# A change to a kernel

A Trainium2 kernel in raw Bass. Each change is traced through the code before it is run; then its result is given, and at the end why.

## The inputs

From the reference program:

~~~python
D_MODEL = 1024
BATCH = 1
SEQ = 256
DEPTH = 1
N_HEADS = 16
HEAD_DIM = 64
ATTN_W = N_HEADS * HEAD_DIM
Q_BLOCK = 128
LRU_W = D_MODEL
N_LRU_BLOCKS = 16
LRU_BLOCK = LRU_W // N_LRU_BLOCKS
CONV_W = 4
LRU_C = 8.0
N_BRANCHES = 2
IN_COLS = 3 * ATTN_W + N_HEADS + 2 * LRU_W + N_BRANCHES * D_MODEL
SPLITS = (ATTN_W, 2 * ATTN_W, 3 * ATTN_W, 3 * ATTN_W + N_HEADS,
          3 * ATTN_W + N_HEADS + LRU_W, 3 * ATTN_W + N_HEADS + 2 * LRU_W)
N_EXPERTS = 32
TOP_K = 4
D_EXPERT = D_MODEL
SWIGLU_ALPHA = 1.702
SWIGLU_LIMIT = 7.0
EXPERT_BLOCK = 256
RMS_EPS = 1e-6
kernel_name = "hybrid_fox_rglru_moe_block"
_drawn_inputs = setup_inputs
def setup_inputs(seed: int = 0) -> dict:
    key = jax.random.key(seed)
    ks = jax.random.split(key, 24)
    L, D, E, I = DEPTH, D_MODEL, N_EXPERTS, D_EXPERT
    nrm = lambda k, shape, s: jax.random.normal(k, shape, jnp.float32) * s
    u = jax.random.uniform(ks[9], (L, LRU_W), jnp.float32, 0.9, 0.999)
    p = u ** (1.0 / LRU_C)
    return {
        "x": nrm(ks[0], (BATCH, SEQ, D), 1.0),
        "norm1_scale": 1.0 + nrm(ks[1], (L, D), 0.02),
        "w_in": nrm(ks[2], (L, D, IN_COLS), D ** -0.5),
        "f_bias": 2.0 + nrm(ks[3], (L, N_HEADS), 0.5),
        "gate_bias": nrm(ks[4], (L, N_BRANCHES * D), 0.02),
        "conv_w": nrm(ks[5], (L, CONV_W, LRU_W), CONV_W ** -0.5),
        "conv_b": nrm(ks[6], (L, LRU_W), 0.02),
        "rg_wa": nrm(ks[7], (L, N_LRU_BLOCKS, LRU_BLOCK, LRU_BLOCK), LRU_BLOCK ** -0.5),
        "rg_ba": nrm(ks[8], (L, N_LRU_BLOCKS, LRU_BLOCK), 0.02),
        "rg_wx": nrm(ks[10], (L, N_LRU_BLOCKS, LRU_BLOCK, LRU_BLOCK), LRU_BLOCK ** -0.5),
        "rg_bx": nrm(ks[11], (L, N_LRU_BLOCKS, LRU_BLOCK), 0.02),
        "rg_lambda": jnp.log(p / (1.0 - p)),
        "w_attn_proj": nrm(ks[12], (L, ATTN_W, D), ATTN_W ** -0.5),
        "w_rec_proj": nrm(ks[13], (L, LRU_W, D), LRU_W ** -0.5),
        "w_out": nrm(ks[14], (L, D, D), D ** -0.5),
        "norm2_scale": 1.0 + nrm(ks[15], (L, D), 0.02),
        "router_w": nrm(ks[16], (L, D, E), D ** -0.5),
        "router_b": nrm(ks[17], (L, E), 0.01),
        "moe_w1": nrm(ks[18], (L, E, D, 2 * I), D ** -0.5),
        "moe_b1": nrm(ks[19], (L, E, 2 * I), 0.02),
        "moe_w2": nrm(ks[20], (L, E, I, D), I ** -0.5),
        "moe_b2": nrm(ks[21], (L, E, D), 0.02),
        "final_norm_scale": 1.0 + nrm(ks[22], (D,), 0.02),
    }
def setup_inputs(seed=0):
    import zlib
    import numpy as np
    out = dict(_drawn_inputs(seed))
    spreads = {}
    factors = {'gate_bias': 10.237,
     'rg_ba': 15.421,
     'rg_bx': 10.443,
     'moe_b1': 5.281,
     'moe_b2': 6.088,
     'final_norm_scale': 22.706}
    for name, (base, spread) in spreads.items():
        noise = np.random.default_rng([zlib.crc32(name.encode()), seed]).standard_normal(out[name].shape)
        drawn = base * np.exp(spread * noise) if base else spread * noise
        out[name] = __import__('jax').numpy.asarray(drawn.astype(out[name].dtype))
    for name, factor in factors.items():
        out[name] = (out[name] * factor).astype(out[name].dtype)
    return out
~~~

## The kernel

This version passes the check below. Parts that the changes do not touch are left out, as marked.

~~~python
import concourse.bass as bass
from concourse import mybir
from contextlib import ExitStack
fp32 = mybir.dt.float32
fp32r = mybir.dt.float32r
i32 = mybir.dt.int32
u32 = mybir.dt.uint32
ALU = mybir.AluOpType
ACT = mybir.ActivationFunctionType
AXX = mybir.AxisListType.X
P = 128
T = 256
TT = T // P
D = 1024
DC = D // P
HEADS = 16
DH = 64
PAIRS = HEADS // 2
CONV = 4
E = 32
TOPK = 4
EP = E // 2
CAP = 64
# ... lines 24 to 29 left out
NEG = -1.0e30
NOT_HERE = -1000.0
GELU_A = 0.044715
GELU_C = 0.7978845608028654
NB = 512
R = 6
SLOT = 4096
# ... lines 37 to 43 stand in the diff
Y0 = X0 + D
G0 = Y0 + D
CH_X, CH_Q, CH_K, CH_V, CH_Y, CH_G, CH_AP, CH_RP, CH_O = 0, 2, 4, 6, 8, 10, 14, 16, 18
MIX_CHUNKS = 20
# ... lines 48 to 54 stand in the diff
G0_PAIR, G1_PAIR = 5, 4
G0_ROUND, G1_ROUND = 1 + EP * G0_PAIR + 2, 1 + EP * G1_PAIR + 2
def build(nc, x, norm1_scale, w_in, f_bias, gate_bias, conv_w, conv_b, rg_wa, rg_ba, rg_wx, rg_bx,
          rg_lambda, w_attn_proj, w_rec_proj, w_out, norm2_scale, router_w, router_b,
          moe_w1, moe_b1, moe_w2, moe_b2, final_norm_scale, out):
    ctx = ExitStack()
    with ctx:
        def sb(name, shape, dt=fp32):
            return ctx.enter_context(nc.sbuf_tensor(name, shape, dt))
        def sem(name):
            return ctx.enter_context(nc.semaphore(name))
        def place(name, before_, shape):
            with ExitStack() as held:
                if before_:
                    held.enter_context(nc.sbuf_tensor(name + "_before", [P, before_], fp32))
                return held.enter_context(nc.sbuf_tensor(name, shape, fp32r))
# ... lines 71 to 73 left out
        ring = sb("ring", [P, R, SLOT])
        ROW = 2048
# ... lines 76 to 82 left out
        arena = sb("arena", [P, 12, ROW])
        def row(n):
            return arena[:, n, :]
# ... lines 86 to 89 left out
        xs = by_token(row(0))
# ... lines 91 to 110 left out
        xn2 = by_token(row(2))
        xn2T = by_chan(row(1))
        yS = row(1)[:, 0:1024]
# ... lines 114 to 123 left out
        selGT = r6[:, 512:768].rearrange("p (t s) -> p t s", t=TT)
# ... lines 125 to 129 left out
        posm = r6[:, 1472:1544].rearrange("p (t e) -> p t e", t=TT)
        top8 = r6[:, 1544:1560].rearrange("p (t k) -> p t k", t=TT)
        idx8 = r6[:, 1560:1576].rearrange("p (t k) -> p t k", t=TT).bitcast(u32)
# ... lines 133 to 174 stand in the diff
        full = [sem(f"full{i}") for i in range(4)]
        free = [sem(f"free{i}") for i in range(4)]
        pv_full, f_full, gates_full, scores_full = sem("pv_full"), sem("f_full"), sem("gates_full"), sem("scores_full")
        pt_full, o_full = sem("pt_full"), sem("o_full")
        logits_full, pos_full = sem("logits_full"), sem("pos_full")
        b1_used, hidden_full, y_full = sem("b1_used"), sem("hidden_full"), sem("y_full")
        g_full = [sem("g0_full"), sem("g1_full")]
        act_step = sem("act_step")
        xnH_ready, high, recH_ready, mergedH_ready = sem("xnH_ready"), sem("high"), sem("recH_ready"), sem("mergedH_ready")
# ... lines 184 to 190 stand in the diff
        ms_ready, xn_ready, pvT_ready, sp_ready = sem("ms_ready"), sem("xn_ready"), sem("pvT_ready"), sem("sp_ready")
        negc_ready, xc_ready, lru_m, h_ready = sem("negc_ready"), sem("xc_ready"), sem("lru_m"), sem("h_ready")
        scores_read, negmx_ready, probs_ready = sem("scores_read"), sem("negmx_ready"), sem("probs_ready")
        gelu_lin, rec_ready = sem("gelu_lin"), sem("rec_ready")
        mask_ready, rounds_ready = sem("mask_ready"), sem("rounds_ready")
        scatter_empty = sem("scatter_empty")
# ... lines 197 to 203 stand in the diff
        def wait_mix_chunk_used(eng, n):
            b, before_ = use(U_O + 2 + n - CH_O if n >= CH_O else U_X + 2 * n + 1)
            eng.wait_ge(full[b], before_ + 1)
        def wait_mix_half_used(eng, n, h):
            if CH_V <= n < CH_V + 2:
                wait_mix_chunk_used(eng, n)
            else:
                b, before_ = use(U_X + 2 * n + h)
                eng.wait_ge(full[b], before_ + 1)
        def chunk(n):
            return ring[:, n % RAW, :].rearrange("p (k n) -> p k n", k=DC)
        def w_high(n):
# ... lines 216 to 221 stand in the diff
        def split_low(eng, engine, u, done):
            eng.wait_ge(high, u + 1)
            n, c = u // 2, half_cols(u)
            engine.tensor_tensor(w_low(n)[:, :, c], chunk(n)[:, :, c], w_high(n)[:, :, c], ALU.subtract) \
                  .then_inc(done, 1)
        def further_rounds(eng, body):
            eng.wait_ge(rounds_ready, 1)
# ... lines 229 to 234 left out
        def _(sp_):
# ... lines 236 to 239 left out
            def rows(first, count, src):
# ... lines 241 to 255 left out
            for first, col, count in ((CH_X, X0, 2), (CH_Q, Q0, 2), (CH_K, K0, 2), (CH_V, V0, 2),
# ... lines 257 to 259 left out
                if first == CH_X:
                    sp_.wait_ge(wbd_zero, 1)
                    for g, w in enumerate((rg_wa, rg_wx)):
                        for b in range(2):
                            sp_.dma_start(wbd[b * 64:(b + 1) * 64, g, :, b * 64:(b + 1) * 64],
                                          w[0].rearrange("(c b) i j -> b i c j", b=2)[b]).then_inc(wbd_in, 16)
            for first, w in ((CH_AP, w_attn_proj), (CH_RP, w_rec_proj), (CH_O, w_out)):
# ... lines 267 to 281 stand in the diff
                if j < W1_CHUNKS - 1:
                    sp_.wait_ge(w1_used, g * (W1_CHUNKS - 1) + (j + 1))
                elif j == W1_CHUNKS - 1:
                    sp_.wait_ge(hidden_full, g * 4 + 4)
                elif j < PAIR_CHUNKS - 1:
# ... lines 287 to 324 stand in the diff
            def link(ins):
                step[0] += 1
                ins.then_inc(pool_step, 1)
                pool.wait_ge(pool_step, step[0])
            pl = nc.gpsimd
            link(pl.memset(ident[:], 0.0))
            pl.affine_select(out=ident[:], in_=ident[:], compare_op=ALU.not_equal, fill=1.0, base=0,
# ... lines 332 to 337 stand in the diff
            for j in (0, 2):
                pl.affine_select(out=causal[:, j, :], in_=causal[:, j, :], compare_op=ALU.is_ge,
                                 fill=NEG, base=0, pattern=[[-1, P]], channel_multiplier=1) \
                  .then_inc(consts_ready, 1)
            pl.iota(slot_no[:], pattern=[[1, CAP]], base=0, channel_multiplier=0,
                    allow_small_or_imprecise_dtypes=True).then_inc(consts_ready, 1)
            pl.iota(expert_no[:], pattern=[[1, E]], base=0, channel_multiplier=0,
                    allow_small_or_imprecise_dtypes=True).then_inc(consts_ready, 1)
# ... lines 346 to 356 stand in the diff
            def gelu_arg_out(n):
                c = slice(2 * n, 2 * n + 2)
                b, before_ = use(U_Y + n)
                pool.wait_ge(free[b], before_ + 1)
                pool.wait_ge(h_ready, DC)
                pl.tensor_tensor(gtmp[:, c, :], yT[:, c, :], yT[:, c, :], ALU.mult).then_inc(gelu_sq, 1)
                pool.wait_ge(gelu_lin, n + 1)
                pl.tensor_tensor(gtmp[:, c, :], gtmp[:, c, :], yT[:, c, :], ALU.mult).then_inc(gelu_arg, 1)
# ... lines 365 to 376 left out
            def gate_round(r):
                with pool.Fori(0, EP) as i:
                    g = pool.snap(i + r * EP)
                    for j in range(2):
                        c = slice(j * NB, (j + 1) * NB)
                        pool.wait_ge(sig_ready, g * 2 + (j + 1))
                        pool.wait_ge(act_ready, g * 2 + 1)
                        pl.tensor_tensor(gated[:, c], glu[:, c], sig[:, c], ALU.mult) \
# ... lines 385 to 390 stand in the diff
            def split(u):
                pe.wait_ge(low_odd if u % 2 else low_even, u // 2 + 1)
            def mm3(out_, stationary, moving, start, stop):
                mm(out_, stationary[0], moving[0], start=start, stop=False)
                mm(out_, stationary[0], moving[1], start=False, stop=False)
                return mm(out_, stationary[1], moving[0], start=False, stop=stop)
            xn_parts = (xnH, xnL)
            pe.wait_ge(ident_ready, 1)
# ... lines 399 to 458 left out
            for n in range(4):
                half, t = n // 2, n % 2
# ... lines 461 to 468 left out
            def scores(p):
                if p == 0:
                    pe.wait_ge(negc_ready, 1)
                    for n in range(4):
                        pe.wait_ge(free[use(U_K + n)[0]], use(U_K + n)[1] + 1)
                else:
# ... lines 475 to 481 stand in the diff
                        rows = slice(DH * a, DH * (a + 1))
                        last = mm(bank[4 + a][:, t * P:t * P + (t + 1) * P], qT[rows, p, t * P:(t + 1) * P],
                                  kT[rows, p, 0:(t + 1) * P], start=False, stop=(t == 0))
# ... lines 485 to 493 left out
            def values(p, a):
                h = 2 * p + a
                rows = slice(DH * a, DH * (a + 1))
# ... lines 497 to 546 left out
            for n in range(4):
                t, half = n // 2, n % 2
                b, before_ = use(U_O + n)
                if n == 3:
                    transposed2(0)
                for h in range(2):
                    split(2 * (CH_O + half) + h)
# ... lines 554 to 564 stand in the diff
            pe.wait_ge(mask_ready, 2)
            mm(bank[7][:, E:2 * E], before[:], mask[:, 1, :], start=False, stop=True)
            mm(bank[7][:, 2 * E:3 * E], ones[:], mask[:, 0, :], start=True, stop=False)
            mm(bank[7][:, 2 * E:3 * E], ones[:], mask[:, 1, :], start=False, stop=True).then_inc(pos_full, 1)
            def gather(number):
                pe.wait_ge(sel_ready, number)
                for j in range(2):
                    for c in range(4):
                        for t in range(TT):
                            last = mm(G[j][:, c * P:(c + 1) * P],
# ... lines 575 to 585 stand in the diff
                if not isinstance(r, int):
                    pe.wait_ge(g_free[0], u0)
                    pe.wait_ge(g_free[1], u1)
                gather(r * (EP + 1) + 1)
                with pe.Fori(0, EP) as i:
# ... lines 591 to 609 stand in the diff
                                s = slice(e * CAP, (e + 1) * CAP)
                                last = mm(H[b][s, :], xgT[:, k, s], w[:, e, b * NB:(b + 1) * NB],
                                          start=False, stop=(k == W1_CHUNKS - 1))
                            if k == W1_CHUNKS - 1:
                                last.then_inc(hidden_full, 1)
# ... lines 615 to 624 stand in the diff
                        last = tr(G[0][:, t * P:(t + 1) * P], selG[:, t, :], ident[:])
                    last.then_inc(g_full[0], 1)
                    for j in range(2):
                        pe.wait_ge(act_ready, g * 2 + (j + 2))
                        if j == 0:
                            pe.wait_ge(g_free[1], a1 + 3)
                        else:
                            pe.wait_ge(g_free[0], a0 + 4)
                        for c in range(4):
                            last = tr(G[1 - j][:, c * P:(c + 1) * P],
                                      actS[:, (4 * j + c) * P:(4 * j + c + 1) * P], ident[:])
                        last.then_inc(g_full[1 - j], 1)
# ... lines 637 to 648 stand in the diff
                        for kk in range(2):
                            k = 2 * m + kk
                            for half in range(2):
                                for e in range(2):
                                    s = slice(e * CAP, (e + 1) * CAP)
                                    last = mm(Y[half][s, :], actT[:, k, s], w[:, e, kk, half * NB:(half + 1) * NB],
                                              start=False, stop=(k == DC - 1))
                                if k == DC - 1:
# ... lines 657 to 674 stand in the diff
        def _(act):
            step = [0]
            fn = nc.scalar.activation
            def link(ins):
                step[0] += 1
                ins.then_inc(act_step, 1)
                act.wait_ge(act_step, step[0])
# ... lines 682 to 691 left out
            for n in (0, 2):
                b, before_ = use(U_XNT + n)
                act.wait_ge(full[b], before_ + 1)
                for c in range(2):
                    last = fn(xnT[:, 2 * n + c, :], bank[b][:, c * T:(c + 1) * T], ACT.Copy,
                              scale=pvT[:, PV_N1 + 2 * n + c:PV_N1 + 2 * n + c + 1])
# ... lines 698 to 725 left out
            def gates(c):
# ... lines 727 to 731 left out
                fn(ixT[:, c, :], z[:, T:2 * T], ACT.Tanh, bias=pvH[:, PV_BX + c:PV_BX + c + 1],
                   scale=0.5).then_inc(gates_read, 1)
                link(fn(uT[:, c, :], aT[:, c, :], ACT.Tanh, bias=sp[:, 1, c:c + 1], scale=sp[:, 1, c:c + 1]))
                fn(aT[:, c, :], aT[:, c, :], ACT.Exp, bias=sp[:, 2, c:c + 1],
                   scale=sp[:, 2, c:c + 1]).then_inc(lru_u, 1)
# ... lines 737 to 744 left out
            for n in range(4):
                half, t = n // 2, n % 2
# ... lines 747 to 762 left out
            for s in range(12):
# ... lines 764 to 766 left out
                if s < PAIRS:
                    for a in range(2):
                        act.wait_ge(negmx_ready, 2 * s + a + 1)
                        for t in range(2):
                            cols = slice(t * P, t * P + (t + 1) * P)
# ... lines 772 to 792 left out
                if 1 <= s <= 4:
                    n = s - 1
                    act.wait_ge(gelu_arg, n + 1)
                    fn(gtmp[:, 2 * n:2 * n + 2, :], gtmp[:, 2 * n:2 * n + 2, :], ACT.Tanh,
                       scale=GELU_C).then_inc(gelu_tanh, 1)
                if 0 <= p < PAIRS:
                    act.wait_ge(o_full, p + 1)
                    fn(attnH[:, p, :], bank[7][:, 0:T], ACT.Copy).then_inc(o_read, 1)
                if 1 <= s <= 4:
                    c = slice(2 * (s - 1), 2 * (s - 1) + 2)
                    act.wait_ge(rec_ready, s)
                    fn(recH[:, c, :], hT[:, c, :], ACT.Copy).then_inc(recH_ready, 1)
                split_high(2 * CH_Y + s + 4)
            for n in range(4):
                split_high(2 * CH_AP + n + 4)
            wait_mix_chunk_used(act, CH_AP + 1)
# ... lines 809 to 815 stand in the diff
                act.wait_ge(summed, n + 1)
                fn(mergedH[:, c, :], gA[:, c, :], ACT.Copy).then_inc(mergedH_ready, 1)
            def xn2T_out(t):
                b, before_ = use(U_XNT2 + 2 * t)
                act.wait_ge(full[b], before_ + 1)
                fn(xn2T[:, 0:4, t * P:(t + 1) * P], bank[b][:, :].rearrange("p (c t) -> p c t", c=4),
                   ACT.Copy).then_inc(free[b], 1)
            root(1, 0)
# ... lines 824 to 829 stand in the diff
                   accum_out=rout[:, 2 + t:3 + t]).then_inc(top_exp, 1)
            def gather_out(uses):
                for j in range(2):
                    act.wait_ge(g_full[j], uses[j] + 1)
                    fn(xgT[:, 4 * j:4 * j + 4, :], G[j][:, :].rearrange("p (c s) -> p c s", c=4),
                       ACT.Copy).then_inc(g_free[j], 1)
            def expert_round(r):
                u0, u1 = r * G0_ROUND, r * G1_ROUND
                gather_out((u0, u1))
                with act.Fori(0, EP) as i:
                    g = act.snap(i + r * EP)
                    a0 = u0 + 1 + i * G0_PAIR
                    a1 = u1 + 1 + i * G1_PAIR
# ... lines 843 to 850 left out
                    for j in range(2):
                        act.wait_ge(g_full[1 - j], (a1 + 4) if j == 0 else (a0 + 5))
                        fn(actT[:, 4 * j:4 * j + 4, :], G[1 - j][:, :].rearrange("p (c s) -> p c s", c=4),
                           ACT.Copy).then_inc(g_free[1 - j], 1)
                    act.wait_ge(y_full, g * 2 + 1)
                    fn(yS[:, 0:NB], Y[0][:, :], ACT.Copy).then_inc(y0_out, 1)
            expert_round(0)
            further_rounds(act, expert_round)
            for t in range(TT):
# ... lines 860 to 868 stand in the diff
            v = nc.vector
            def link(ins):
                step[0] += 1
                ins.then_inc(dve_step, 1)
                dve.wait_ge(dve_step, step[0])
            def half(n):
                return slice(n * NB, (n + 1) * NB)
            def square_sum(t, h):
                link(v.tensor_tensor_reduce(out=squares[:, t, half(h)], in0=xs[:, t, half(h)], in1=xs[:, t, half(h)],
                                            scale=1.0, scalar=0.0, op0=ALU.mult, op1=ALU.add,
# ... lines 879 to 882 left out
            def inv_rms(k, t):
                dve.wait_ge(std_ready, TT * k + t + 1)
                link(v.reciprocal(stat[:, 2 * TT + t:2 * TT + t + 1], stat[:, TT + t:TT + t + 1]))
                return stat[:, 2 * TT + t:2 * TT + t + 1]
# ... lines 887 to 909 left out
            for n in range(4):
                dve.wait_ge(xnH_ready, n + 1)
                c = slice(2 * n, 2 * n + 2)
                v.tensor_tensor(xnL[:, c, :], xnT[:, c, :], xnH[:, c, :], ALU.subtract).then_inc(xnL_ready, 1)
# ... lines 914 to 917 left out
            low(2)
            dve.wait_ge(f_l, 1)
            link(v.tensor_scalar(ftmp[:, T:2 * T], bank[4][0:HEADS, 0:T], fb[:, 0:1], 0.0, ALU.add, ALU.min))
# ... lines 921 to 927 stand in the diff
                                     ALU.mult, ALU.add))
                for j in range(1, CONV):
                    ins = v.scalar_tensor_tensor(xc[:, c, :], xp[:, c, j:j + T], w[j], xc[:, c, :], ALU.mult, ALU.add)
# ... lines 931 to 967 left out
            link(v.tensor_tensor(row(5), row(4), row(5), ALU.mult))
            for c in range(DC):
                v.tensor_tensor_scan(hT[:, c, :], aT[:, c, :], ixT[:, c, :], 0.0, ALU.mult, ALU.add).then_inc(h_ready, 1)
            low(2 * CH_V + 6)
# ... lines 972 to 978 stand in the diff
                        dve.wait_ge(pt_full, 2 * (p - 2) + a + 1)
                    for t in range(2):
                        cols = slice(t * P, t * P + (t + 1) * P)
                        m = 2 * a + t
                        last = v.tensor_tensor_reduce(
                            out=probs[:, q, a, cols], in0=bank[4 + a][:, cols],
# ... lines 985 to 990 left out
                for a in range(2):
                    dve.wait_ge(exp_ready, 4 * p + 2 * a + 2)
                    link(v.reciprocal(den[:, q, 2 * a:2 * a + 2], den[:, q, 2 * a:2 * a + 2]))
                    for t in range(2):
                        cols = slice(t * P, t * P + (t + 1) * P)
# ... lines 996 to 1041 left out
            def x1(t):
# ... lines 1043 to 1050 left out
                inv = inv_rms(1, t)
# ... lines 1052 to 1054 left out
            def xn2T_out(t):
                b, before_ = use(U_XNT2 + 2 * t + 1)
                dve.wait_ge(full[b], before_ + 1)
                v.tensor_copy(xn2T[:, 4:8, t * P:(t + 1) * P], bank[b][:, :].rearrange("p (c t) -> p c t", c=4)) \
                 .then_inc(free[b], 1)
            def choose(t):
# ... lines 1061 to 1063 left out
                link(v.max_index(out=idx8[:, t, :], in_max=top8[:, t, :], in_values=lg[:, t, :]))
                v.tensor_scalar(rout[:, t:t + 1], top8[:, t, 0:1], -1.0, None, ALU.mult).then_inc(top_neg, 1)
                link(v.tensor_copy(idxf[:, t, :], idx8[:, t, :]))
                link(v.tensor_tensor(oneh[:, t], expert_no[:, :].unsqueeze(1).to_broadcast([P, TOPK, E]),
# ... lines 1068 to 1074 stand in the diff
            xn2T_out(0)
            x1(1)
            choose(0)
# ... lines 1078 to 1082 left out
            v.tensor_scalar(posm[:, :, 0:E], posm[:, :, 0:E], NOT_HERE, None, ALU.add).then_inc(posm_ready, 1)
# ... lines 1084 to 1100 left out
            def expert_round(r):
                u0, u1 = r * G0_ROUND, r * G1_ROUND
                if not isinstance(r, int):
                    dve.wait_ge(g_free[0], u0)
                    dve.wait_ge(g_free[1], u1)
                    v.tensor_scalar(posm, posm, -float(CAP), None, ALU.add).then_inc(posm_ready, 1)
                dve.wait_ge(posm_ready, r + 1)
                v.tensor_tensor(sel4, numbers, of_pair(posm, 0), ALU.is_equal).then_inc(sel_ready, 1)
                if isinstance(r, int):
                    link(v.memset(yS, 0.0))
# ... lines 1111 to 1123 stand in the diff
                    a1 = u1 + 1 + i * G1_PAIR
                    i2 = i * 2
                    dve.wait_ge(g_full[0], a0)
                    dve.wait_ge(g_full[1], a1)
                    v.tensor_tensor(selG4, numbers, of_pair(posm, i2), ALU.is_equal).then_inc(slots_eq, 1)
                    dve.wait_ge(slots_eq, g + 1)
                    v.tensor_tensor(selG4, selG4, of_pair(gateE, i2), ALU.mult).then_inc(selG_ready, 1)
                    v.tensor_tensor(sel4, numbers, of_pair(posm, i2 + 2), ALU.is_equal).then_inc(sel_ready, 1)
                    for j in range(2):
# ... lines 1133 to 1136 left out
                        v.tensor_scalar(lin[:, c], H[2 + j][:, :], -LIMIT, LIMIT, ALU.max, ALU.min) \
                         .then_inc(lin_ready, 1)
                    for j in range(2):
                        c = slice(j * NB, (j + 1) * NB)
                        dve.wait_ge(gated_ready, g * 2 + (j + 2))
                        dve.wait_ge(lin_ready, g * 2 + (j + 2))
                        v.scalar_tensor_tensor(actS[:, c], lin[:, c], 1.0, gated[:, c], ALU.add, ALU.mult) \
                         .then_inc(act_ready, 1)
# ... lines 1145 to 1162 stand in the diff
def kernel(**inputs):
    import numpy as np
    import concourse.bacc as bacc
# ... lines 1166 to 1176 left out
~~~

## The check

Each version is built for the chip and then run in the instruction-level simulator with its race detector on. The run must end, and the outputs must be finite and agree with the reference within bounds. A version can fail by a data race, a semaphore race, a deadlock, NaN or inf, wrong values, a read of memory that it has not written, or a refusal by the build. The simulator fills memory that was never written with NaN and refuses most reads of bytes that still belong to an earlier tile.

## Change 1, to the kernel above

~~~diff
--- before.py
+++ after.py
@@ -37,7 +37,7 @@
 RAW = 3
 HI = 3
 LOW_X = 5
-SLOT_ORDER = (5, 2, 0, 3, 1, 4)
+SLOTS = 8
 Q0, K0, V0 = 0, D, 2 * D
 F0 = 3 * D
 X0 = F0 + HEADS
@@ -48,7 +48,7 @@
 W1_CHUNKS = DC
 W2_CHUNKS = DC // 2
 PAIR_CHUNKS = W1_CHUNKS + W2_CHUNKS
-assert PAIR_CHUNKS == 2 * R
+SLOT_OF = [(5, 7, 2, 6, 0, 3, 1, 4)[j % SLOTS] for j in range(PAIR_CHUNKS)]
 U_XNT, U_X, U_Q, U_K, U_V, U_Y, U_G, U_AP, U_RP, U_O, U_XNT2 = 0, 4, 8, 12, 16, 20, 24, 32, 36, 40, 44
 MIX_USES = 48
 PV_N1, PV_CW, PV_CB, PV_BA, PV_BX, PV_LAM, PV_GB, PV_ROWS = 0, 8, 40, 48, 56, 64, 72, 88
@@ -133,42 +133,44 @@
         idxf = r6[:, 1576:1592].rearrange("p (t k) -> p t k", t=TT)
         gk = r6[:, 1592:1600].rearrange("p (t k) -> p t k", t=TT)
         rout = r6[:, 1600:1632]
-        b1s = row(9)[0:2, :]
-        b2s = row(10)[0:2, 0:D]
-        rw = row(10)[:, D:D + DC * E].rearrange("p (k e) -> p k e", k=DC)
-        rb = row(10)[:, D + DC * E:D + DC * E + E]
         n2b = row(11)[:, 0:D]
-        fnb = row(11)[:, D:2 * D]
+        fnb = row(11)[:, 0:D]
+        b1s = row(11)[0:8, D:D + NB]
+        b2s = row(11)[32:36, D:D + NB]
+        rw = row(11)[:, D + NB:D + NB + DC * E].rearrange("p (k e) -> p k e", k=DC)
+        rb = row(11)[:, D + NB + DC * E:D + NB + DC * E + E]
         ident = sb("ident", [P, P])
         causal = sb("causal", [P, 3, P])
         before = sb("before", [P, P])
         ones = sb("ones", [P, P])
         slot_no = sb("slot_no", [P, CAP])
         expert_no = sb("expert_no", [P, E])
-        halves = sb("halves", [2, P])
         pvT = sb("pvT", [P, PV_ROWS])
         pvH = sb("pvH", [P, PV_ROWS])
         sp = sb("sp", [P, 3, DC])
         fb = sb("fb", [HEADS, 1])
-        negc = sb("negc", [HEADS, T + P])
+        negc_parts = ctx.enter_context(nc.sbuf_tensor("negc_parts", [DH, T + P], fp32r))
+        head_rows = ctx.enter_context(nc.sbuf_tensor("head_rows", [DH, HEADS], fp32r))
         stat = sb("stat", [P, 3 * TT])
         sumsq = sb("sumsq", [P, TT, 2])
         eps = sb("eps", [P, 1])
         probs = sb("probs", [P, 2, 2, 3 * P])
         ftmp = probs[0:HEADS, :, :, :].rearrange("p a b c -> p (a b c)")
+        negc = ftmp[:, 2 * T:2 * T + T + P]
         mx = sb("mx", [P, 2, 4])
         den = sb("den", [P, 2, 4])
         pT = sb("pT", [P, 2, 3 * P])
         rounds_i = sb("rounds_i", [P, 1], i32)
         bank = [ctx.enter_context(nc.psum_tensor(f"bank{i}", [P, NB], fp32)) for i in range(8)]
         H, G, Y = bank[0:4], bank[4:6], bank[6:8]
-        slot_full = [sem(f"slot_full{i}") for i in range(R)]
+        slot_full = [sem(f"slot_full{i}") for i in range(SLOTS)]
         x_in, wf_in, pv_in, fb_in = [sem("x0_in"), sem("x1_in")], sem("wf_in"), sem("pv_in"), sem("fb_in")
-        wbd_in, rw_in, rb_in, norms_in = sem("wbd_in"), sem("rw_in"), sem("rb_in"), sem("norms_in")
+        wbd_in, rw_in, rb_in, norms_in, final_in = sem("wbd_in"), sem("rw_in"), sem("rb_in"), sem("norms_in"), sem("final_in")
         b1_full, b2_full, out_done = sem("b1_full"), sem("b2_full"), sem("out_done")
         ident_ready, consts_ready, pool_step = sem("ident_ready"), sem("consts_ready"), sem("pool_step")
         low_odd = sem("low_odd")
-        recL_ready = sem("recL_ready")
+        recL_ready, scaled = sem("recL_ready"), sem("scaled")
+        rows_zero = sem("rows_zero")
         wbd_zero, xp_zero, eps_ready = sem("wbd_zero"), sem("xp_zero"), sem("eps_ready")
         gelu_sq, gelu_arg, gated_ready = sem("gelu_sq"), sem("gelu_arg"), sem("gated_ready")
         w1_used, w2_used = sem("w1_used"), sem("w2_used")
@@ -184,7 +186,7 @@
         std_ready, lam_l, f_l = sem("std_ready"), sem("lam_l"), sem("f_l")
         gates_read, lru_u, lru_i, lru_root = sem("gates_read"), sem("lru_u"), sem("lru_i"), sem("lru_root")
         exp_ready, pt_read, o_read, gelu_tanh = sem("exp_ready"), sem("pt_read"), sem("o_read"), sem("gelu_tanh")
-        top_exp, sig_ready, y0_out = sem("top_exp"), sem("sig_ready"), sem("y0_out")
+        top_exp, sig_ready, y0_out, fin_ready = sem("top_exp"), sem("sig_ready"), sem("y0_out"), sem("fin_ready")
         dve_step = sem("dve_step")
         xnL_ready, low_even = sem("xnL_ready"), sem("low_even")
         attn_ready, summed, merged_ready = sem("attn_ready"), sem("summed"), sem("merged_ready")
@@ -197,7 +199,7 @@
         top_neg = sem("top_neg")
         sel_ready, selG_ready, posm_ready = sem("sel_ready"), sem("selG_ready"), sem("posm_ready")
         glu_ready, lin_ready, slots_eq, act_ready = sem("glu_ready"), sem("lin_ready"), sem("slots_eq"), sem("act_ready")
-        y1_out, fin_ready = sem("y1_out"), sem("fin_ready")
+        y1_out, inv_ready, summed_up = sem("y1_out"), sem("inv_ready"), sem("summed_up")
         g_free = [sem("g0_free"), sem("g1_free")]
         def use(n):
             return n % 4, n // 4
@@ -216,6 +218,12 @@
             return high_w[:, n % 2, :].rearrange("p (k n) -> p k n", k=DC)
         def w_low(n):
             return low_w[:, n % RAW, :].rearrange("p (k n) -> p k n", k=DC)
+        def expert_slot(j):
+            n = SLOT_OF[j]
+            return ring[:, n, :] if n < R else \
+                arena[:, 2 * n - 5:2 * n - 3, :].rearrange("p a b -> p (a b)")
+        def load_biases(eng, table, dst, first, done):
+            eng.dma_start(dst, table[0, first, :].rearrange("e (b n) -> (e b) n", n=NB)).then_inc(done, 16)
         def half_cols(u):
             return slice(u % 2 * 2 * P, (u % 2 + 1) * 2 * P)
         HALF_CHUNKS = 2 * MIX_CHUNKS
@@ -267,15 +275,15 @@
                 for j in range(2):
                     mix_chunk(first + j, w[0][:, j * NB:(j + 1) * NB])
             def load(j, i):
-                s = SLOT_ORDER[j % R]
+                s, dst = SLOT_OF[j], expert_slot(j)
                 if j < W1_CHUNKS:
-                    sp_.dma_start(ring[:, s, :].rearrange("p (e n) -> p e n", e=2),
+                    sp_.dma_start(dst.rearrange("p (e n) -> p e n", e=2),
                                   moe_w1[0, bass.ds(i * 2, 2), j * P:(j + 1) * P, :]
                                   .rearrange("e p n -> p e n")).then_inc(slot_full[s], 16)
                     return
                 k = 2 * (j - W1_CHUNKS)
                 for e in range(2):
-                    sp_.dma_start(ring[:, s, e * 2048:(e + 1) * 2048].rearrange("p (k n) -> p k n", k=2),
+                    sp_.dma_start(dst[:, e * 2048:(e + 1) * 2048].rearrange("p (k n) -> p k n", k=2),
                                   moe_w2[0, bass.ds(i * 2 + e, 1), k * P:(k + 2) * P, :]
                                   .rearrange("e (k p) n -> p (e k) n", p=P)).then_inc(slot_full[s], 16)
             def wait_used(g, j):
@@ -287,38 +295,50 @@
                     sp_.wait_ge(w2_used, g * (W2_CHUNKS - 1) + (j - W1_CHUNKS + 1))
                 else:
                     sp_.wait_ge(y_full, g * 2 + 2)
+            def wait_slot(g, j):
+                wait_used(g, j + SLOTS if j + SLOTS < PAIR_CHUNKS else j)
             def load_round(r):
                 if isinstance(r, int):
-                    for j in range(R):
-                        wait_mix_chunk_used(sp_, (CH_G + 3, 17, 18, 18, 19, 19)[j])
+                    for j in range(SLOTS):
+                        if j == 3:
+                            sp_.wait_ge(merged_ready, 4)
+                        else:
+                            wait_mix_chunk_used(sp_, (CH_G + 3, CH_AP + 1, 17, None, 18, 18, 19, 19)[j])
                         if j == 1:
-                            sp_.dma_start(b1s, moe_b1[0, 0:2, :]).then_inc(b1_full, 16)
-                            sp_.dma_start(b2s, moe_b2[0, 0:2, :]).then_inc(b2_full, 16)
+                            load_biases(sp_, moe_b1, b1s, slice(0, 2), b1_full)
+                            load_biases(sp_, moe_b2, b2s, slice(0, 2), b2_full)
                         load(j, 0)
                 else:
-                    sp_.wait_ge(b1_used, r * EP)
-                    sp_.dma_start(b1s, moe_b1[0, 0:2, :]).then_inc(b1_full, 16)
                     wait_used(r * EP - 1, PAIR_CHUNKS - 1)
-                    sp_.dma_start(b2s, moe_b2[0, 0:2, :]).then_inc(b2_full, 16)
-                    for j in range(R):
+                    load_biases(sp_, moe_b2, b2s, slice(0, 2), b2_full)
+                    for j in range(SLOTS):
+                        wait_slot(r * EP - 1, j)
                         load(j, 0)
                 with sp_.Fori(0, EP - 1) as i:
                     g = sp_.snap(i + r * EP)
-                    for j in range(R, PAIR_CHUNKS):
-                        wait_used(g, j - R)
+                    for j in range(SLOTS, PAIR_CHUNKS):
+                        wait_used(g, j - SLOTS)
                         load(j, i)
-                    sp_.wait_ge(b1_used, g + 1)
-                    sp_.dma_start(b1s, moe_b1[0, bass.ds(i * 2 + 2, 2), :]).then_inc(b1_full, 16)
-                    for j in range(R):
-                        wait_used(g, PAIR_CHUNKS - R + j)
+                        if j == SLOTS:
+                            sp_.wait_ge(b1_used, g + 1)
+                            load_biases(sp_, moe_b1, b1s, bass.ds(i * 2 + 2, 2), b1_full)
+                    for j in range(SLOTS):
+                        wait_slot(g, j)
                         load(j, i + 1)
-                        if j == R - 1 - W2_CHUNKS + 2:
-                            sp_.dma_start(b2s, moe_b2[0, bass.ds(i * 2 + 2, 2), :]).then_inc(b2_full, 16)
-                for j in range(R, PAIR_CHUNKS):
-                    wait_used(r * EP + (EP - 1), j - R)
+                        if j == 0:
+                            load_biases(sp_, moe_b2, b2s, bass.ds(i * 2 + 2, 2), b2_full)
+                for j in range(SLOTS, PAIR_CHUNKS):
+                    wait_used(r * EP + (EP - 1), j - SLOTS)
                     load(j, EP - 1)
+                sp_.wait_ge(b1_used, r * EP + EP)
+                load_biases(sp_, moe_b1, b1s, slice(0, 2), b1_full)
             load_round(0)
             further_rounds(sp_, load_round)
+            for n in range(2 * TT):
+                t, cols = n // 2, slice((n % 2) * NB, (n % 2 + 1) * NB)
+                sp_.wait_ge(fin_ready, n + 1)
+                sp_.dma_start(out[0, t * P:(t + 1) * P, cols], xn2[:, t, cols]).then_inc(out_done, 16)
+            sp_.wait_ge(out_done, 16 * 2 * TT)
         @block.gpsimd
         def _(pool):
             step = [0]
@@ -332,6 +352,8 @@
                              pattern=[[-1, P]], channel_multiplier=1).then_inc(ident_ready, 1)
             pl.memset(eps[:], EPS).then_inc(eps_ready, 1)
             pl.memset(row(6), 0.0).then_inc(wbd_zero, 1)
+            pl.memset(negc_parts[:].bitcast(fp32), 0.0).then_inc(rows_zero, 1)
+            pl.memset(head_rows[:].bitcast(fp32), 0.0).then_inc(rows_zero, 1)
             pl.memset(xp[:, :, 0:CONV - 1], 0.0).then_inc(xp_zero, 1)
             pl.memset(ones[:], 1.0).then_inc(consts_ready, 1)
             link(pl.memset(causal[:], 0.0))
@@ -346,11 +368,6 @@
             link(pl.memset(before[:], 1.0))
             pl.affine_select(out=before[:], in_=before[:], compare_op=ALU.is_gt, fill=0.0, base=0,
                              pattern=[[1, P]], channel_multiplier=-1).then_inc(consts_ready, 1)
-            link(pl.memset(halves[:], 1.0))
-            link(pl.affine_select(out=halves[:], in_=halves[:], compare_op=ALU.is_ge, fill=0.0, base=0,
-                                  pattern=[[1, P]], channel_multiplier=-CAP))
-            pl.affine_select(out=halves[:], in_=halves[:], compare_op=ALU.is_gt, fill=0.0, base=CAP,
-                             pattern=[[-1, P]], channel_multiplier=CAP).then_inc(consts_ready, 1)
             def low(u):
                 if u % 2 and u < HALF_CHUNKS:
                     split_low(pool, pl, u, low_odd)
@@ -385,6 +402,11 @@
                           .then_inc(gated_ready, 1)
             gate_round(0)
             further_rounds(pool, gate_round)
+            pool.wait_ge(final_in, 16)
+            pool.wait_ge(summed_up, 1)
+            for n in range(2 * TT):
+                t, cols = n // 2, slice((n % 2) * NB, (n % 2 + 1) * NB)
+                pl.tensor_tensor(xn2[:, t, cols], xs[:, t, cols], fnb[:, cols], ALU.mult).then_inc(scaled, 1)
         @block.tensor
         def _(pe):
             mm, tr = nc.tensor.matmul, nc.tensor.transpose
@@ -475,7 +497,7 @@
                     pe.wait_ge(scores_read, 2 * p)
                 for a in range(2):
                     h = 2 * p + a
-                    mm(bank[4 + a][:, 0:3 * P], ident[0:HEADS, h:h + 1].to_broadcast([HEADS, P]), negc[:, :],
+                    mm(bank[4 + a][:, 0:3 * P], head_rows[:, h:h + 1].to_broadcast([DH, P]), negc_parts[:, :],
                        start=True, stop=False)
                 for t in (1, 0):
                     for a in range(2):
@@ -554,11 +576,24 @@
                 pe.wait_ge(free[b], before_)
                 last = token_rows(bank[b], (mergedH, mergedL), t, CH_O + half, merged_ready)
                 last.then_inc(full[b], 1)
+            def row_on_slots(out_, rows, n):
+                p0 = 32 if rows is b2s else 0
+                k = 4 if rows is b2s else 8
+                return mm(out_, ident[p0:p0 + k, p0 + n:p0 + n + 1].to_broadcast([k, CAP]), rows[:, :],
+                          start=True, stop=False)
+            def first_biases(banks):
+                for b in banks:
+                    for e in range(2):
+                        last = row_on_slots(H[b][e * CAP:(e + 1) * CAP, :], b1s, e * 4 + b)
+                return last
             pe.wait_ge(rw_in, 16)
             logits(0)
+            pe.wait_ge(b1_full, 16)
+            first_biases((0, 1))
             transposed2(1)
             logits(1)
-            pe.wait_ge(consts_ready, 7)
+            first_biases((2, 3)).then_inc(b1_used, 1)
+            pe.wait_ge(consts_ready, 6)
             pe.wait_ge(mask_ready, 1)
             mm(bank[7][:, 0:E], before[:], mask[:, 0, :], start=True, stop=True)
             mm(bank[7][:, E:2 * E], ones[:], mask[:, 0, :], start=True, stop=False)
@@ -575,11 +610,14 @@
                                       xn2[:, t, (4 * j + c) * P:(4 * j + c + 1) * P], sel[:, t, :],
                                       start=(t == 0), stop=(t == TT - 1))
                     last.then_inc(g_full[j], 1)
-            def scatter(uses):
+            def scatter(uses, y_out, last=False):
                 for n in range(4):
                     t, half = n // 2, n % 2
-                    pe.wait_ge(g_free[half], uses[half] + t)
-                    mm(G[half][:, :], selGT[:, t, :], yS[:, half * NB:(half + 1) * NB],
+                    if t == 0:
+                        pe.wait_ge((y0_out, y1_out)[half], y_out)
+                    if t == 0 or not last:
+                        pe.wait_ge(g_free[half], uses[half] + t)
+                    mm((Y if last and t else G)[half][:, :], selGT[:, t, :], yS[:, half * NB:(half + 1) * NB],
                        start=True, stop=True).then_inc(g_full[half], 1)
             def expert_round(r):
                 u0, u1 = r * G0_ROUND, r * G1_ROUND
@@ -591,19 +629,11 @@
                     g = pe.snap(i + r * EP)
                     a0 = u0 + 1 + i * G0_PAIR
                     a1 = u1 + 1 + i * G1_PAIR
-                    pe.wait_ge(glu_ready, g * 2 + 1)
-                    pe.wait_ge(lin_ready, g * 2 + 1)
-                    pe.wait_ge(b1_full, g * 16 + 16)
-                    for b in range(4):
-                        for e in range(2):
-                            s = slice(e * CAP, (e + 1) * CAP)
-                            last = mm(H[b][s, :], halves[:, s], b1s[:, b * NB:(b + 1) * NB], start=True, stop=False)
-                    last.then_inc(b1_used, 1)
                     pe.wait_ge(g_free[0], a0)
                     pe.wait_ge(g_free[1], a1)
                     for k in range(W1_CHUNKS):
-                        s_ = SLOT_ORDER[k % R]
-                        w = ring[:, s_, :].rearrange("p (e n) -> p e n", e=2)
+                        s_ = SLOT_OF[k]
+                        w = expert_slot(k).rearrange("p (e n) -> p e n", e=2)
                         pe.wait_ge(slot_full[s_], slot_fill(g, k))
                         for b in range(4):
                             for e in range(2):
@@ -615,10 +645,8 @@
                         if k < W1_CHUNKS - 1:
                             last.then_inc(w1_used, 1)
                     gather(r * (EP + 1) + (i + 2))
-                    pe.wait_ge(y0_out, g + 1)
-                    pe.wait_ge(y1_out, g + 1)
                     pe.wait_ge(scatter_empty, r + 1)
-                    scatter((a0 + 1, a1 + 1))
+                    scatter((a0 + 1, a1 + 1), g + 1)
                     pe.wait_ge(selG_ready, g + 1)
                     pe.wait_ge(g_free[0], a0 + 3)
                     for t in range(TT):
@@ -637,12 +665,11 @@
                     pe.wait_ge(b2_full, g * 16 + 16)
                     for half in range(2):
                         for e in range(2):
-                            s = slice(e * CAP, (e + 1) * CAP)
-                            mm(Y[half][s, :], halves[:, s], b2s[:, half * NB:(half + 1) * NB], start=True, stop=False)
+                            row_on_slots(Y[half][e * CAP:(e + 1) * CAP, :], b2s, e * 2 + half)
                     pe.wait_ge(g_free[1], a1 + 4)
                     for m in range(W2_CHUNKS):
-                        s_ = SLOT_ORDER[(W1_CHUNKS + m) % R]
-                        w = ring[:, s_, :].rearrange("p (e k n) -> p e k n", e=2, k=2)
+                        s_ = SLOT_OF[W1_CHUNKS + m]
+                        w = expert_slot(W1_CHUNKS + m).rearrange("p (e k n) -> p e k n", e=2, k=2)
                         pe.wait_ge(slot_full[s_], slot_fill(g, W1_CHUNKS + m))
                         if m == 2:
                             pe.wait_ge(g_free[0], a0 + 5)
@@ -657,18 +684,18 @@
                                     last.then_inc(y_full, 1)
                         if m < W2_CHUNKS - 1:
                             last.then_inc(w2_used, 1)
+                    pe.wait_ge(glu_ready, g * 2 + 3)
+                    pe.wait_ge(lin_ready, g * 2 + 3)
+                    pe.wait_ge(b1_full, g * 16 + 32)
+                    first_biases(range(4)).then_inc(b1_used, 1)
                 done = (r + 1) * EP
-                pe.wait_ge(y0_out, done + 1)
-                pe.wait_ge(y1_out, done + 1)
-                scatter((u0 + 1 + EP * G0_PAIR, u1 + 1 + EP * G1_PAIR))
+                scatter((u0 + 1 + EP * G0_PAIR, u1 + 1 + EP * G1_PAIR), done + 1, last=True)
             def slot_fill(g, j):
-                s = SLOT_ORDER[j % R]
+                s = SLOT_OF[j]
                 mix = len([n for n in range(MIX_CHUNKS) if n % RAW == s])
-                per = [16 if m < W1_CHUNKS else 32 for m in range(PAIR_CHUNKS) if SLOT_ORDER[m % R] == s]
-                upto = sum((16 if m < W1_CHUNKS else 32) for m in range(j + 1) if SLOT_ORDER[m % R] == s)
+                per = [16 if m < W1_CHUNKS else 32 for m in range(PAIR_CHUNKS) if SLOT_OF[m] == s]
+                upto = sum((16 if m < W1_CHUNKS else 32) for m in range(j + 1) if SLOT_OF[m] == s)
                 return g * sum(per) + (16 * mix + upto)
-            for n in range(4):
-                pe.wait_ge(free[n], MIX_USES // 4)
             expert_round(0)
             further_rounds(pe, expert_round)
         @block.scalar
@@ -809,7 +836,6 @@
             act.dma_start(rw, router_w[0].rearrange("(k p) e -> p k e", p=P)).then_inc(rw_in, 16)
             act.dma_start(rb[:], router_b[0].partition_broadcast(P)).then_inc(rb_in, 16)
             act.dma_start(n2b, norm2_scale[0].partition_broadcast(P)).then_inc(norms_in, 16)
-            act.dma_start(fnb, final_norm_scale.partition_broadcast(P)).then_inc(norms_in, 16)
             for n in range(4):
                 c = slice(2 * n, 2 * n + 2)
                 split_high(2 * CH_RP + n + 4)
@@ -824,6 +850,8 @@
             xn2T_out(0)
             root(1, 1)
             xn2T_out(1)
+            act.wait_ge(xn_ready, TT + 4)
+            act.dma_start(fnb, final_norm_scale.partition_broadcast(P)).then_inc(final_in, 16)
             for t in range(TT):
                 act.wait_ge(top_neg, t + 1)
                 fn(gk[:, t, :], top8[:, t, 0:TOPK], ACT.Exp, bias=rout[:, t:t + 1],
@@ -860,9 +888,10 @@
                 root(2, t)
             for n in range(2 * TT):
                 t, cols = n // 2, slice((n % 2) * NB, (n % 2 + 1) * NB)
-                act.wait_ge(fin_ready, n + 1)
-                act.dma_start(out[0, t * P:(t + 1) * P, cols], xn2[:, t, cols]).then_inc(out_done, 16)
-            act.wait_ge(out_done, 16 * 2 * TT)
+                act.wait_ge(scaled, n + 1)
+                act.wait_ge(inv_ready, t + 1)
+                fn(xn2[:, t, cols], xn2[:, t, cols], ACT.Copy, scale=stat[:, 2 * TT + t:2 * TT + t + 1]) \
+                    .then_inc(fin_ready, 1)
         @block.vector
         def _(dve):
             step = [0]
@@ -921,7 +950,14 @@
             link(v.tensor_tensor(ftmp[:, 0:T], ftmp[:, 0:T], ftmp[:, T:2 * T], ALU.subtract))
             link(v.memset(ftmp[:, T:2 * T], 1.0))
             link(v.tensor_tensor_scan(negc[:, P:P + T], ftmp[:, T:2 * T], ftmp[:, 0:T], 0.0, ALU.mult, ALU.add))
-            v.tensor_copy(negc[:, 0:P], negc[:, P:2 * P]).then_inc(negc_ready, 1)
+            link(v.tensor_copy(negc[:, 0:P], negc[:, P:2 * P]))
+            dve.wait_ge(rows_zero, 2)
+            dve.wait_ge(ident_ready, 1)
+            link(v.tensor_copy(negc_parts[0:HEADS, :], negc))
+            link(v.tensor_tensor(negc, negc, negc_parts[0:HEADS, :], ALU.subtract))
+            link(v.tensor_copy(negc_parts[32:32 + HEADS, :], negc))
+            link(v.tensor_copy(head_rows[0:HEADS, :], ident[0:HEADS, 0:HEADS]))
+            v.tensor_copy(head_rows[32:32 + HEADS, :], ident[32:32 + HEADS, 32:32 + HEADS]).then_inc(negc_ready, 1)
             def conv(c):
                 w = [pvT[:, PV_CW + j * DC + c:PV_CW + j * DC + c + 1] for j in range(CONV)]
                 link(v.tensor_scalar(xc[:, c, :], xp[:, c, 0:T], w[0], pvT[:, PV_CB + c:PV_CB + c + 1],
@@ -972,7 +1008,7 @@
             def softmax(p):
                 q = p % 2
                 if p == 0:
-                    dve.wait_ge(consts_ready, 7)
+                    dve.wait_ge(consts_ready, 6)
                 for a in range(2):
                     dve.wait_ge(scores_full, 2 * p + a + 1)
                     if p >= 2:
@@ -1068,7 +1104,7 @@
                                      idxf[:, t, 0:TOPK].unsqueeze(2).to_broadcast([P, TOPK, E]), ALU.is_equal))
                 v.tensor_reduce(mask[:, t, :], oneh[:, t].rearrange("p k e -> p e k"), AXX, ALU.add) \
                  .then_inc(mask_ready, 1)
-            dve.wait_ge(norms_in, 32)
+            dve.wait_ge(norms_in, 16)
             dve.wait_ge(rb_in, 16)
             link(v.memset(posm, NOT_HERE))
             x1(0)
@@ -1111,13 +1147,16 @@
                 v.memset(selGT, 0.0).then_inc(scatter_empty, 1)
                 if isinstance(r, int):
                     gates_and_rounds()
-                def add_back(uses):
+                def add_back(uses, last=False):
                     for n in range(4):
                         t, half = n // 2, n % 2
                         cols = slice(half * NB, (half + 1) * NB)
                         dve.wait_ge(g_full[half], uses[half] + (t + 1))
-                        v.tensor_tensor(xs[:, t, cols], G[half][:, :], xs[:, t, cols], ALU.add) \
-                         .then_inc(g_free[half], 1)
+                        v.tensor_tensor(xs[:, t, cols], (Y if last and t else G)[half][:, :], xs[:, t, cols],
+                                        ALU.add).then_inc(g_free[half], 1)
+                    if last:
+                        for half in range(2):
+                            dve.wait_ge(g_free[half], uses[half] + 2)
                 with dve.Fori(0, EP) as i:
                     g = dve.snap(i + r * EP)
                     a0 = u0 + 1 + i * G0_PAIR
@@ -1145,18 +1184,17 @@
                     add_back((a0 + 1, a1 + 1))
                     dve.wait_ge(y_full, g * 2 + 2)
                     v.tensor_copy(yS[:, NB:2 * NB], Y[1][:, :]).then_inc(y1_out, 1)
-                add_back((u0 + 1 + EP * G0_PAIR, u1 + 1 + EP * G1_PAIR))
+                add_back((u0 + 1 + EP * G0_PAIR, u1 + 1 + EP * G1_PAIR), last=True)
             expert_round(0)
             further_rounds(dve, expert_round)
+            v.memset(mx[:, 0, 0:1], 0.0).then_inc(summed_up, 1)
             for t in range(TT):
                 for h in range(2):
                     square_sum(t, h)
                 mean_square(t)
             for t in range(TT):
-                inv = inv_rms(2, t)
-                for h in range(2):
-                    v.scalar_tensor_tensor(xn2[:, t, half(h)], xs[:, t, half(h)], inv, fnb[:, half(h)],
-                                           ALU.mult, ALU.mult).then_inc(fin_ready, 1)
+                dve.wait_ge(std_ready, TT * 2 + t + 1)
+                v.reciprocal(stat[:, 2 * TT + t:2 * TT + t + 1], stat[:, TT + t:TT + t + 1]).then_inc(inv_ready, 1)
 _INS = ["x", "norm1_scale", "w_in", "f_bias", "gate_bias", "conv_w", "conv_b", "rg_wa", "rg_ba", "rg_wx",
         "rg_bx", "rg_lambda", "w_attn_proj", "w_rec_proj", "w_out", "norm2_scale", "router_w", "router_b",
         "moe_w1", "moe_b1", "moe_w2", "moe_b2", "final_norm_scale"]
~~~

### Trace

1. Hunks in diff order.
- `SLOTS = 8`, `SLOT_OF` replace the six-slot order.
- Biases, `rw`, `rb` move to row 11; `fnb` shares `n2b`'s bytes; `halves` goes; `negc` becomes a view of `ftmp`; fp32r `negc_parts`, `head_rows` are new.
- New semaphores: `final_in`, `scaled`, `rows_zero`, `inv_ready`, `summed_up`, and two more in `slot_full`.
- `expert_slot` maps slots 6, 7 onto arena rows 7-8, 9-10; `load_biases` is added.
- SP: new slot waits, earlier b1 load, output DMAs.
- Pool: two zero memsets, no `halves`, a final multiply.
- PE: score seed, one-hot bias rows, `first_biases` before the loop and at the end of each trip, split `y*_out` waits, last scatter into `Y`.
- ACT: late `fnb` DMA, final scale. DVE: split of `negc`, counts 7 to 6 and 32 to 16, `add_back(last=True)`, `summed_up`, `inv_ready`.

2. Row 11 in columns: `n2b` 0..1023, biases 1024..1535, `rw` 1536..1791, `rb` 1792..1823, all under 2048. `b1s` is on partitions 0-7, `b2s` on 32-35, so they are disjoint. ACT already wrote row 11 after `wait_mix_chunk_used(act, CH_AP + 1)`, and SP takes the same wait (15) at j=1 before `load_biases`. That settles row 11.

3. Do slots 6 and 7 overwrite live data? Slot 7 (rows 9, 10) also waits for chunk 15; the old `rw` in row 10 was loaded at that point. Row 9's earlier tenant is in left-out lines. Slot 6 (rows 7, 8) waits `merged_ready` 4; its tenants are left out as well. Neither shows a fault in print. For the ring, raw slots are `n % 3`, high ones `n % 2` from 3: slot 2 last holds 17, slot 0 18, slot 3 18, slots 1 and 4 19. The list at j=2,4,5,6,7 is 17,18,18,19,19 for slots 2,0,3,1,4, which matches.

4. Fill counts. Order by j: 5,7,2,6,0,3,1,4, then 5,7,2,6 for 8..11. Slot 5: j=0 adds 16, j=8 adds 32, 48 per pair. `slot_fill(0,0)=16`, `(0,8)=48`, `(1,0)=64`. Slot 2 has six mix chunks: 96+16=112, then 144. Slot 0 has only j=4: 16 per pair. Each refill follows a use wait: load 8 waits `w1_used >= g*7+1`; the next load 0 goes through `wait_slot`, index 8, `w2_used >= g*3+1`; j=3 maps to 11, `y_full >= 2g+2`; j=7 maps to itself, `hidden_full >= 4g+4`. PE has waited for the full fill before each of those increments, so fills on one semaphore do not overlap.

5. b1 counts. Before the loop PE waits `b1_full` 16 and `b1_used` becomes 1. At g=0 SP waits `b1_used` 1 and loads pair 1, giving 32; PE's tail waits 32. At g=7 the tail waits 144, reached by SP's eighth loop load. At g=15 PE waits 272: first load, 15 loop loads, and the one after `wait_ge(b1_used, r * EP + EP)` (16), total 17*16=272. That load comes after loads 8..11, whose waits PE meets before its tail, and `b1_used` 16 is already reached by the tail at g=14, so no cycle forms. A further round starts with b1 already in `H`; at g=16 SP needs `b1_used` 17 and PE needs 288=18*16.

6. b2: first load 16, then one per trip at j=0, after `w2_used >= 3g+1`. That increment sits on a matmul issued after the b2 reads, and the Trainium skill's TensorE page says matmuls start and complete in program order, so the overwrite is ordered.

7. Does `first_biases((0, 1))` hit banks still being read? `transposed2(0)` has uses 44, 45, banks 0, 1; t=1 has banks 2, 3. The copies out increment `free[b]` as they write `xn2T`, which `logits(t)` reads; its wait is left out but the data needs it. Banks 0, 1 are filled after `logits(0)`, 2, 3 after `logits(1)`. The removed `free[n] >= 12` waits were for these same copies. The removed `glu_ready` and `lin_ready` waits for `g*2+1` return as `g*2+3` at the tail, after both of the trip's increments of each, thus after `H` is read.

8. One-hot rows: b1 row e*4+b against the flattening `(e b) n`; b2 row e*2+half. `ident[32:36, 32+n]` selects row n at partition 32, legal with both operands at 32. Each `start=True` covers 64 partitions, two quadrants; e=1 takes the other two, so its bit clear leaves e=0 alone.

9. Seed. `negc` occupies `ftmp` columns 512..895 of 1536. Its reads are linked before `softmax` writes `probs`. Rows 0-15 get the rounded part, 32-47 the residue; `head_rows` column h has ones at h and 32+h. Are rows 16-31 and 48-63 written? Pool's memsets zero them and DVE waits `rows_zero` 2 before copying, then `negc_ready`. A memset through `bitcast(fp32)` feeding an fp32r matmul is a builder matter on which the Trainium skill does not say anything; it shows no printed violation.

10. `consts_ready`: ones 1, causal 2, iotas 2, before 1 = 6, correct. `norms_in` has one DMA, 16.

11. `fnb` over `n2b`: ACT waits `xn_ready >= TT + 4` = 6. Increments of `xn_ready` are left out; 6 fits two for one norm and four for the other. DVE reaches `x1(1)` without needing `top_exp`, so ACT's in-order wait cannot cycle.

12. Scatter. n=0 waits `y0_out`, n=1 `y1_out`, each before reading its half of `yS`. In the last scatter t=1 writes `Y[0]`, `Y[1]`, already copied out since those waits passed at t=0. uses[0] is 81; DVE's final wait is 83 = `G0_ROUND`; uses[1] 65, 67 = `G1_ROUND`. A further round waits the same values before reusing banks.

13. Tail. `summed_up` follows the `g_free` waits, so every `xs` add has completed before Pool reads. Pool overwrites `xn2`; the last gather preceded the final scatter on PE, whose `g_full` DVE waited for. Does `squares` share `xn2`? It is a view in left-out lines; DVE now writes it beside Pool's multiply, so this is the thinnest place. ACT waits `scaled` n+1 and `inv_ready` t+1, scales in place, raises `fin_ready`; SP waits n+1 for each DMA and 64 at the end. `stat` columns 4 and 5 are separate.

14. Space: `negc` (1536 B) and `halves` (512 B) go, 1536+64 B come, so it shrinks.

15. Nothing printed fails. The riskiest new access is Pool's write of `xn2` next to the end of the experts, closed by `pool.wait_ge(summed_up, 1)` after `dve.wait_ge(g_free[half], uses[half] + 2)`. Residual doubt lies in the hidden tenants of rows 7-9 and `squares` (a race), and in the bitcast memset (a refusal). The forecast is a pass.

Verdict before the run: it passes the check (chance of passing: 75 in 100).

### Result

The version failed with a data race.

~~~text
PsumBankConflict: PSUM bank conflict (core 0): PE WRITE(bank5) and the earlier PE WRITE(bank5) both use PSUM bank 5, partitions 0-31, and nothing orders them: the earlier instruction is PE instruction #715 and engine PE is only synchronized with PE instructions through #641. PSUM collision: two Tensor Engine matmuls from different row tiles (stationary operands at SBUF partitions 0 and 64, tiling mode 64x128) write the same PSUM bank quadrant (partitions 0-127 and 0-127) without ordering. The PE array runs different row tiles of one tiling mode concurrently; on trn2 this is NRT error 1004 (PSUM_COLLISION) at 4 or more fp32 columns per matmul and silently wrong sums at 1-2 columns.
Prior Instruction I-1496 :  PE Matmult out=[dt.float32@bank5_set:[[512, 128], [1, 384]]] in=[dt.float32r@negc_parts_set:[[384, 64], [1, 384]], dt.float32r@head_rows_set+1:[[16, 64], [0, 128]]] start_tensor_calc=True stop_tensor_calc=False tile_size=(64, 128) tile_position=(0, 0) 
Current Instruction I-1498 :  PE Matmult out=[dt.float32@bank5_set+128:[[512, 128], [1, 256]]] in=[dt.float32@arena_set+1593344:[[24576, 64], [1, 256]], dt.float32@arena_set+1591424:[[24576, 64], [1, 128]]] start_tensor_calc=False stop_tensor_calc=False tile_size=(64, 128) tile_position=(64, 0) 
~~~

## Trying a fix

The message pairs two PE writes to `bank5`, which is `bank[4 + a]` at a=1. I-1496 is the seed, from `negc_parts` and `head_rows` column 1: 64 rows, tile size (64, 128), row tile 0. I-1498 is the score matmul, whose `rows` are 64 to 127: same mode, row tile 64. PE queue order does not order such a pair. The old seed used 16 rows, so its mode was another one. The change's `[DH, ...]` shapes and `to_broadcast([DH, P])` set the fault off. A repair must give the seed either row tile 64 or a different mode. Making it 128 rows deep needs no second copy of the parts, because the Pool memsets zero the added rows. The one-hot biases have 8 and 4 rows, and their banks' other printed writers are 128 rows deep.

~~~diff
--- before.py
+++ after.py
@@ -150,6 +150,6 @@
         sp = sb("sp", [P, 3, DC])
         fb = sb("fb", [HEADS, 1])
-        negc_parts = ctx.enter_context(nc.sbuf_tensor("negc_parts", [DH, T + P], fp32r))
-        head_rows = ctx.enter_context(nc.sbuf_tensor("head_rows", [DH, HEADS], fp32r))
+        negc_parts = ctx.enter_context(nc.sbuf_tensor("negc_parts", [P, T + P], fp32r))
+        head_rows = ctx.enter_context(nc.sbuf_tensor("head_rows", [P, HEADS], fp32r))
         stat = sb("stat", [P, 3 * TT])
         sumsq = sb("sumsq", [P, TT, 2])
@@ -498,5 +498,5 @@
                 for a in range(2):
                     h = 2 * p + a
-                    mm(bank[4 + a][:, 0:3 * P], head_rows[:, h:h + 1].to_broadcast([DH, P]), negc_parts[:, :],
+                    mm(bank[4 + a][:, 0:3 * P], head_rows[:, h:h + 1].to_broadcast([P, P]), negc_parts[:, :],
                        start=True, stop=False)
                 for t in (1, 0):
~~~

The seed becomes a 128-row matmul, so it is no longer a different row tile of the scores' mode. Rows 64 to 127 of both operands are zero, written before `rows_zero` reaches 2 and so before `negc_ready`, and add nothing. The bytes per partition stay the same. What remains is a fault later in the run that this one hid: likely candidates are the unprinted bytes of `squares` beside Pool's last multiply, and the tenants of slots 6 and 7. Chance of passing: 82 in 100.

The patched version passed the check.

The pass confirms that a 128-row seed ends the collision and that no hidden fault follows in the simulator, neither at `squares` nor at slots 6 and 7; the patched version was not run on a chip. It cures the fault without a wait and keeps the split of `negc`, giving up only the 64-row height of the seed. That the 16-row seed had another mode is inferred; no message gives it. The try's "A repair must give the seed either row tile 64 or a different mode" is too strict: a semaphore wait on PE between the seed and the score matmul would also order the pair. Row tile 64 would fit only the seed for a=1, since the scores for a=0 run on row tile 0.

## Why change 1 failed

The deciding rule is that two different row tiles of one tiling mode may not write one bank quadrant unordered. The message states it, and the Trainium skill's PSUM page gives the same, with error 1004 at 4 or more fp32 columns. These matmuls write 384 and 256, so a chip can meet the same collision.

Before the change the seed contracted over 16 partitions, so it likely ran in a smaller tiling mode than the scores, outside that rule.

The trace in hindsight. Step 9 went wrong. It asked whether rows 16-31 and 48-63 of the new operands were written, and took the seed as sound once they were. It never compared the contraction height before and after, 16 against 64, nor looked at the next matmul into the same bank. `[DH, T + P]` with `DH = 64`, beside `qT[rows, p, ...]` and `bank[4 + a]` as output of both, showed the pair. Step 15's "Nothing printed fails" repeats the miss, and neither of its residual doubts names these matmuls.

Step 6 relied on matmuls starting and completing in program order. That serves its own purpose, overwriting b2 after its reads, but does not license two row tiles writing one bank. Step 8 looked at operand partitions for the bias rows, but only for legality. Those seeds have K of 8 or 4 and the matmuls accumulated onto them have K=128, so they do not form such a pair. The slot, bias and `g_free` counts in steps 4, 5 and 12 recount correctly.

To carry over. When a change alters the contraction height or start partition of a matmul, list each neighbouring matmul into the same PSUM bank quadrants with its row tile and tile size. Two different row tiles of one mode can collide there when nothing orders them, even though both are on the Tensor Engine.
